# A change to a kernel

A Trainium2 kernel in raw Bass. Each change is traced through the code before it is run; then its result is given, and at the end why.

## The inputs

From the reference program:

~~~python
D_MODEL = 2048
BATCH = 1
SEQ = 256
DEPTH = 2
CHUNK = 64
N_A_LAYERS = DEPTH // 2
N_B_LAYERS = DEPTH - N_A_LAYERS
HG_KDIM = 128
HG_HEADS = D_MODEL // HG_KDIM
HG_VDIM = D_MODEL // HG_HEADS
HG_FDIM = HG_HEADS * HG_KDIM
HG_BLOCK = CHUNK // 4
FOX_HDIM = 128
FOX_HEADS = D_MODEL // FOX_HDIM
Q_BLOCK = 128
FORGET_BIAS_INIT = 2.0
EPS = 1e-6
DEPTH_2 = 1
RNN_WIDTH = D_MODEL
RNN_BLOCKS = 16
CONV_WIDTH = 4
RG_C = 8.0
N_HEADS = 16
HEAD_DIM = D_MODEL // N_HEADS
KV_RANK = 512
IDX_HEADS = 16
IDX_DIM = 64
TOPK_MAX = 256
PEER_HEADS = 8
PEER_KEYS = 128
PEER_EXPERTS = PEER_KEYS * PEER_KEYS
PEER_QDIM = 256
PEER_TOPK = 16
PEER_CHUNK = 128
SPLITS = (RNN_WIDTH, N_HEADS * HEAD_DIM, KV_RANK, IDX_HEADS * IDX_DIM, IDX_DIM, IDX_HEADS, D_MODEL, D_MODEL)
IN_WIDTH = sum(SPLITS)
_drawn_inputs = setup_inputs
def setup_inputs(seed=0):
    out = dict(first_inputs(seed))
    for name, value in second_inputs(seed + 1).items():
        if name != "x":
            out[name + "_2"] = value
    return out
def setup_inputs(seed=0):
    import zlib
    import numpy as np
    out = dict(_drawn_inputs(seed))
    spreads = {}
    factors = {'k_norm_w': 3.372,
     'b_q_norm_w': 3.721,
     'b_out_norm_w': 2.962,
     'rg_ba_2': 19.397,
     'rg_bx_2': 11.483,
     'kv_norm_g_2': 4.129,
     'idx_ln_g_2': 3.333,
     'idx_ln_b_2': 5.631,
     'conv_b_2': 3.027,
     'norm_ffn_g_2': 3.403}
    for name, (base, spread) in spreads.items():
        noise = np.random.default_rng([zlib.crc32(name.encode()), seed]).standard_normal(out[name].shape)
        drawn = base * np.exp(spread * noise) if base else spread * noise
        out[name] = __import__('jax').numpy.asarray(drawn.astype(out[name].dtype))
    for name, factor in factors.items():
        out[name] = (out[name] * factor).astype(out[name].dtype)
    return out
~~~

## The kernel

This version passes the check below. Parts that the changes do not touch are left out, as marked.

~~~python
from contextlib import ExitStack
import concourse.bass as bass
from concourse import mybir
ALU = mybir.AluOpType
ACT = mybir.ActivationFunctionType
AX = mybir.AxisListType
F32 = mybir.dt.float32
F32R = mybir.dt.float32r
I32 = mybir.dt.int32
U32 = mybir.dt.uint32
ds = bass.ds
P = 128
D = 2048
T = 256
KC = D // P
NT = T // P
HEADS = 16
PAIRS = HEADS // 2
G = 2 * P
W2 = 2 * T
EPS = 1e-6
HD_SCALE = float(P) ** -0.5
LEVELS = 7
SC = P + T
NEG = -1e30
TAKEN = -3.3e38
KV_RANK = 512
RC = KV_RANK // P
IDX_HEADS = 16
IDX_DIM = 64
TOPK = min(256, T // 4)
RG_C = 8.0
PEER_HEADS = 8
PEER_TOPK = 16
SLOTS_PER_TOKEN = PEER_HEADS * PEER_TOPK
BJ = 32
BLOCKS = P // BJ
TG = T // BJ
FH = KC // 2
PRM = {}
# ... lines 41 to 48 left out
NPRM = PRM["idx_b"] + 1
UNITS = {"A": 64, "OA": 16, "FG": 1, "F": 64, "OF": 16, "X": 13, "C": 64, "OC": 16, "Q": 16,
         "U0": 32, "U1": 32, "V0": 32, "U2": 32, "V1": 32, "U3": 32, "V2": 32, "V3": 32}
BASE = {}
# ... lines 53 to 56 left out
ALL_UNITS = _n
PEER_ORDER = [(_k[0], int(_k[1])) for _k in UNITS if _k[0] in "UV"]
PER_PAIR = 8
RAW = 4
NORM_AT = {"A": 0, "F": 1, "C": 2, "Q": 3}
SPLIT_AT = {"A": 0, "F": 8, "C": 24, "Q": 32}
MIX_AT = {"A": 0, "F": PAIRS, "C": 2 * PAIRS}
def past_zero(value):
    return not isinstance(value, int) or value > 0
def unit(i, c, per_unit, more):
    return i * (PER_PAIR * per_unit) + (c * per_unit + more)
def program(nc, x_fm, prm_h, f_bias_h, w_in_a, w_out_a, w_fgate, w_kv, w_in_b, w_out_b, w_latent, w_ikey, w_iquery, w_in_c,
            rg_wa, rg_wx, w_uk, w_uv, w_out_c, w_q, keys1, keys2, peer_u, peer_v, out):
    ctx = ExitStack()
    with ctx:
        def sb_in(stack, name, shape, dt=F32):
            return stack.enter_context(nc.sbuf_tensor(name, shape, dt))
        def sem(name):
            return ctx.enter_context(nc.semaphore(name))
        def sb(name, shape, dt=F32):
            return sb_in(ctx, name, shape, dt)
# ... lines 78 to 99 left out
        B = [ctx.enter_context(nc.psum_tensor(f"bank{b}", [P, 512], F32)) for b in range(8)]
        w_loaded = [sem(f"w_loaded{s}") for s in range(RAW)]
        hi_ready = sem("hi_ready")
        lo_ready = sem("lo_ready")
        mm_done = sem("mm_done")
# ... lines 105 to 124 left out
        def per_stage(stage, names):
            return {n: sem(f"{stage}_{n}") for n in names.split()}
# ... lines 127 to 136 left out
        sQ = per_stage("Q", "keys_in kt_done kt_ready qp_ready sc_done sc_ready sub_ready gexp_ready routed rt_done "
                            "ghi_ready slots_ready z_read pairs_ready g_done g_read gated ah_ready al_ready x_added "
                            "zsq_ready zss_done zrs_ready y_ready stored")
        m = ExitStack()
# ... lines 141 to 143 left out
        QL = [sb_in(m, f"QL{n}", [P, W2]) for n in range(LEVELS + 1)]
        KL = [sb_in(m, f"KL{n}", [P, W2]) for n in range(LEVELS + 1)]
        TL = [sb_in(m, f"TL{n}", [P, W2 >> n]) for n in range(LEVELS)]
        lmask = sb_in(m, "lmask", [P, LEVELS, P // 2])
        AT = sb_in(m, "AT", [P, 2 * NT, P])
# ... lines 149 to 177 left out
        probT_f = sb_in(m, "probT_f", [P, 2, SC])
        fz = [(prob_f if n < 3 else probT_f)[0:HEADS, :, :].rearrange("p a b -> p (a b)")[:, (n % 3) * T:(n % 3 + 1) * T]
              for n in range(5)]
        nmax_f = sb_in(m, "nmax_f", [P, 4])
# ... lines 182 to 261 left out
        def col(name, j):
            return prm[:, ds(j + PRM[name], 1)] if not isinstance(j, int) else prm[:, PRM[name] + j:PRM[name] + j + 1]
        def chunk(t, j, n=1):
            return t[:, ds(j, n), :].rearrange("p k t -> p (k t)")
        def halves(t, h):
            return t.rearrange("p (b two r) -> p b two r", two=2, r=h)
        def over(t, n):
            return t.unsqueeze(2).broadcast_to([P, t.shape[1], n])
        block = ctx.enter_context(nc.Block())
        @block.sync
        def _(eng):
            def load(i, c, src):
                if past_zero(unit(i, c, 2, 2 - 2 * RAW)):
                    eng.wait_ge(lo_ready, unit(i, c, 2, 2 - 2 * RAW))
                    eng.sem_inc(sp_passed, 1)
                eng.dma_start(raw[:, c % RAW, :], src).then_inc(w_loaded[c % RAW], 16)
            def one(w, n):
                return w[ds(n, 1)].rearrange("o p n -> p (o n)")
            def pairs(stage, sources, more=None):
                def body(i):
                    for r, (w, at) in enumerate(sources):
                        for j in range(2):
                            load(i, BASE[stage] + 2 * r + j, one(w, i * 2 + (at + j)))
                        if r == 1 and more is not None:
                            more(i)
                body(0)
                with eng.Fori(1, PAIRS) as i:
                    body(i)
            def row(stage, w, n, first=0):
                for c in range(n):
                    load(0, BASE[stage] + first + c, one(w, c))
# ... lines 293 to 304 left out
            def small(i):
                if past_zero(i * 2):
                    eng.wait_ge(sC["kv_done"], i * 2)
                    eng.sem_inc(sp_passed, 1)
                else:
                    eng.wait_ge(sX["relu_used"], IDX_HEADS)
                for j in range(2):
                    eng.dma_start(uk[:, j], w_uk[ds(i * 2 + j, 1)].rearrange("h (c p) d -> p (h c) d", p=P)).then_inc(sC["small_in"], 16)
                    eng.dma_start(uv[:, :, j], w_uv[ds(i * 2 + j, 1)].rearrange("h (c p) d -> p (h c) d", p=P)).then_inc(sC["small_in"], 16)
                for dst, src in ((wa, rg_wa), (wx, rg_wx)):
                    eng.dma_start(dst[:, :, :], src[ds(i * 2, 2)].rearrange("n c d -> c n d")).then_inc(sC["small_in"], 16)
# ... lines 316 to 321 left out
            def block_of(name, table, b):
                with eng.Fori(0, BJ // PER_PAIR) as i:
                    for c in range(PER_PAIR):
                        load(i, BASE[f"{name}{b}"] + c, one(table, i * PER_PAIR + (b * BJ + c)))
            for name, b in PEER_ORDER:
                block_of(name, peer_u if name == "U" else peer_v, b)
            for c in range(FH):
                eng.wait_ge(sQ["y_ready"], c + 1)
# ... lines 330 to 332 left out
        def _(eng):
# ... lines 334 to 358 left out
            def low_part(i, c):
                for half in range(2):
                    k = slice(half * KC // 2, (half + 1) * KC // 2)
                    eng.wait_ge(hi_ready, i * (2 * RAW) + (2 * c + half + 1))
                    eng.tensor_tensor(wl[c % 2][:, k, :], raw[:, c % RAW, :].rearrange("p (k n) -> p k n", k=KC)[:, k, :],
                                      wh[c % 2][:, k, :].bitcast(F32), ALU.subtract).then_inc(lo_ready, 1)
            with eng.Fori(0, ALL_UNITS // RAW) as i:
                for c in range(RAW):
                    low_part(i, c)
# ... lines 368 to 370 left out
        def _(eng):
            def product(i, c, out, high, low, fresh=None):
                h_, l_ = wh[c % 2], wl[c % 2]
                for half in range(2):
                    eng.wait_ge(lo_ready, unit(i, c, 2, half + 1))
                    for k in range(half * KC // 2, (half + 1) * KC // 2):
                        if fresh is not None and k % 2 == 0:
                            eng.wait_ge(fresh[0], fresh[1] + k // 2 + 1)
                        eng.matmul(out, h_[:, k, :], high[:, k, :], start=(k == 0), stop=False)
                        eng.matmul(out, h_[:, k, :], low[:, k, :], start=False, stop=False)
                        last = eng.matmul(out, l_[:, k, :], high[:, k, :], start=False, stop=(k == KC - 1))
                    last.then_inc(mm_done, 1)
            def project(stage, s, i, high, low, fresh=None):
                for j in range(2):
                    product(i, BASE[stage] + 2 * s + j, B[s][:, j * T:(j + 1) * T], high, low, fresh if j == 0 else None)
            def product_tok(i, c, out, high, low, n=P, fresh=None):
                h_, l_ = wh[c % 2], wl[c % 2]
                for half in range(2):
                    eng.wait_ge(lo_ready, unit(i, c, 2, half + 1))
                    for k in range(half * KC // 2, (half + 1) * KC // 2):
                        if fresh is not None and k % 2 == 0:
                            eng.wait_ge(fresh[0], fresh[1] + k // 2 + 1)
                        for t in range(NT):
                            tt = slice(t * P, (t + 1) * P)
                            eng.matmul(out[t], high[:, k, tt], h_[:, k, 0:n], start=(k == 0 and t == 0), stop=False,
                                       skip_group_check=True)
                            eng.matmul(out[t], high[:, k, tt], l_[:, k, 0:n], start=False, stop=False, skip_group_check=True)
# ... lines 398 to 400 left out
            def project_tok(stage, s, i, high, low):
                for j in range(2):
                    product_tok(i, BASE[stage] + 2 * s + j, [B[s][:, t * G + j * P:t * G + (j + 1) * P] for t in range(NT)],
                                high, low)
            def norm_sum(name, g):
                eng.wait_ge(sq_ready, 8 * NORM_AT[name] + g + 1)
                for c in range(2):
                    last = eng.matmul(B[4][:, 0:T], ones[:, :], sq[:, g % 2, c * T:(c + 1) * T],
                                      start=(g == 0 and c == 0), stop=(g == KC // 2 - 1 and c == 1))
                last.then_inc(ss_done, 1)
            def out_projection(stage, mixer, name):
                for g in range(KC // 2):
                    if g >= 4:
                        eng.wait_ge(x_ready, 8 * (NORM_AT[name] - 1) + g - 3)
                    for j in range(2):
                        product(0, BASE[stage] + 2 * g + j, B[g % 4][:, j * T:(j + 1) * T], hh, hl,
                                (ol_ready, MIX_AT[mixer]) if g == 0 and j == 0 else None)
                    if g >= 1:
                        norm_sum(name, g - 1)
                norm_sum(name, KC // 2 - 1)
            def pair_loop(body):
                body(0, True)
                with eng.Fori(1, PAIRS) as i:
                    body(i, False)
            def head_sum(bank, src, done):
                eng.matmul(B[bank][:, :], ones[:, :], src[:, :], start=True, stop=True).then_inc(done, 1)
            def transpose_probs(prob, done):
                for j in range(2):
                    for a in range(3):
                        last = eng.transpose(B[6 + j][:, a * P:(a + 1) * P], prob[:, j, a * P:(a + 1) * P], ident[:, :])
                    last.then_inc(done, 1)
            def weigh_values(bank, v, probT, done):
                for j in range(2):
                    c = slice(j * P, (j + 1) * P)
                    o = j * T
                    eng.matmul(B[bank][:, o:o + P], v[:, 0, c], probT[:, j, 0:P], start=True, stop=True)
                    eng.matmul(B[bank][:, o + P:o + T], v[:, 0, c], probT[:, j, P:2 * P], start=True, stop=False)
                    last = eng.matmul(B[bank][:, o + P:o + T], v[:, 1, c], probT[:, j, 2 * P:3 * P], start=False, stop=True)
                last.then_inc(done, 1)
# ... lines 440 to 443 left out
            def a_values(i):
                eng.wait_ge(s["at_ready"], i + 1)
                eng.wait_ge(s["v_ready"], i + 1)
                for j in range(2):
                    c = slice(j * P, (j + 1) * P)
                    eng.matmul(B[4][:, j * T:j * T + P], v_a[:, 0, c], AT[:, 2 * j, :], start=True, stop=True)
                    eng.matmul(B[4][:, j * T + P:(j + 1) * T], v_a[:, 0, c], AToff[:, j, :], start=True, stop=False)
                    last = eng.matmul(B[4][:, j * T + P:(j + 1) * T], v_a[:, 1, c], AT[:, 2 * j + 1, :], start=False, stop=True)
                last.then_inc(s["o_done"], 1)
            def a_norm(i):
                eng.wait_ge(s["osq_ready"], i + 1)
                head_sum(5, osq_a, s["oss_done"])
            def a_levels(i):
# ... lines 457 to 464 left out
                for l in range(LEVELS):
                    h = 1 << l
                    bank, at = (B[5 + l // 2], (l % 2) * T) if l < 6 else (B[3], 0)
                    if l == 6:
                        eng.wait_ge(s["gate_read"], i + 1)
# ... lines 470 to 476 left out
            def a_body(i, first):
                if past_zero(i):
                    eng.wait_ge(s["fz_read"], i)
                project("A", 0, i, hh, hl, (hl_ready, SPLIT_AT["A"]) if first else None)
                if not first:
                    a_values(i - 1)
# ... lines 483 to 505 left out
            def f_transpose(i):
                eng.wait_ge(s["p_ready"], i + 1)
                transpose_probs(prob_f, s["pt_done"])
            def f_values(i):
                eng.wait_ge(s["pt_ready"], i + 1)
                eng.wait_ge(s["v_ready"], i + 1)
                weigh_values(5, v_f, probT_f, s["o_done"])
            def f_norm(i):
                eng.wait_ge(s["osq_ready"], i + 1)
                head_sum(6, osq_f, s["oss_done"])
            def f_body(i, first):
# ... lines 517 to 521 left out
                if past_zero(i):
                    eng.wait_ge(s["qn_ready"], i)
                project("F", 1, i, hh, hl, (hl_ready, SPLIT_AT["F"] + 8) if first else None)
                eng.wait_ge(s["ksq_ready"], i + 1)
                if past_zero(i):
# ... lines 527 to 562 left out
            for c in range(RC):
                product(0, u + c, B[c // 2][:, (c % 2) * T:(c % 2 + 1) * T], hh, hl, (hl_ready, SPLIT_AT["C"]) if c == 0 else None)
            product_tok(0, u + RC, [B[2][:, t * (IDX_DIM + IDX_HEADS):(t + 1) * (IDX_DIM + IDX_HEADS)] for t in range(NT)],
                        hh, hl, IDX_DIM + IDX_HEADS)
# ... lines 567 to 583 left out
            for g in range(4):
                bank = 3 if g % 2 == 0 else 0
                if g == 1:
                    eng.wait_ge(s["ckv_read"], 1)
# ... lines 588 to 604 left out
            def c_transpose(i):
                eng.wait_ge(s["p_ready"], i + 1)
                transpose_probs(prob_c, s["pt_done"])
            def c_values(i):
                eng.wait_ge(s["pt_ready"], i + 1)
                eng.wait_ge(s["v_ready"], i + 1)
                weigh_values(6, v_c, probT_c, s["o_done"])
            def c_body(i, first):
                if past_zero(i):
                    eng.wait_ge(s["xr_read"], i)
                project("C", 0, i, hh, hl)
                if not first:
                    c_transpose(i - 1)
                if past_zero(i):
                    eng.wait_ge(s["q_ready"], i)
                project("C", 1, i, hh, hl)
                eng.wait_ge(s["small_in"], (i + 1) * 96)
                eng.wait_ge(s["xc_ready"], i + 1)
                if past_zero(i):
                    eng.wait_ge(s["kT_ready"], i)
                    eng.wait_ge(s["v_ready"], i)
                for n, w in enumerate((wa, wx)):
                    for j in range(2):
                        last = eng.matmul(B[4 + n][:, j * T:(j + 1) * T], w[:, j, :], xc[:, j, :], start=True, stop=True)
                last.then_inc(s["rg_done"], 1)
                if not first:
                    c_values(i - 1)
                if past_zero(i):
                    eng.wait_ge(s["mix_ready"], i)
                project("C", 2, i, hh, hl)
                eng.wait_ge(s["ri_read"], i + 1)
                for j in range(2):
                    for c in range(RC):
                        last = eng.matmul(B[4][:, j * T:(j + 1) * T], uk[:, j, c, :], ckvT[:, c, :],
                                          start=(c == 0), stop=(c == RC - 1))
                last.then_inc(s["kv_done"], 1)
                for t in range(NT):
                    for c in range(RC):
                        last = eng.matmul(B[5][:, t * G:(t + 1) * G], ckvT[:, c, t * P:(t + 1) * P],
                                          uv[:, c].rearrange("p h d -> p (h d)"), start=(c == 0), stop=(c == RC - 1))
                last.then_inc(s["kv_done"], 1)
                if past_zero(i):
                    eng.wait_ge(s["asig_ready"], i)
                project("C", 3, i, hh, hl)
                eng.wait_ge(s["kT_ready"], i + 1)
                eng.wait_ge(s["q_ready"], i + 1)
                if past_zero(i):
                    eng.wait_ge(s["o_read"], i)
                for j in range(2):
                    for t in range(NT):
                        n = (t + 1) * P
                        last = eng.matmul(B[6 + j][:, t * P:t * P + n], qT_c[:, j, t * P:(t + 1) * P], kT_c[:, j, 0:n],
                                          start=True, stop=True)
                    last.then_inc(s["s_done"], 1)
            pair_loop(c_body)
            c_transpose(PAIRS - 1)
            c_values(PAIRS - 1)
            out_projection("OC", "C", "Q")
            s = sQ
            eng.wait_ge(s["keys_in"], 32)
            for n in range(2):
                last = eng.transpose(B[6][:, n * P:(n + 1) * P], keys[:, n, :], ident[:, :])
            last.then_inc(s["kt_done"], 1)
            def key_scores(g):
                eng.wait_ge(s["qp_ready"], g + 1)
                if g == 0:
                    eng.wait_ge(s["kt_ready"], 1)
                if past_zero(g - 1):
                    eng.wait_ge(s["sc_ready"], g - 1)
                for t in range(NT):
                    for n in range(2):
                        last = eng.matmul(B[4 + g % 2][:, (2 * t + n) * P:(2 * t + n + 1) * P],
                                          qp[:, g % 2, n, t * P:(t + 1) * P], keysT[:, n, :], start=True, stop=True)
                last.then_inc(s["sc_done"], 1)
            for g in range(PEER_HEADS):
                if past_zero(g - 3):
                    eng.wait_ge(s["qp_ready"], g - 3)
                for j in range(2):
                    product(0, BASE["Q"] + 2 * g + j, B[g % 4][:, j * T:(j + 1) * T], hh, hl,
                            (hl_ready, SPLIT_AT["Q"]) if g == 0 and j == 0 else None)
                if g >= 1:
                    key_scores(g - 1)
            key_scores(PEER_HEADS - 1)
            def spread(b, i, c):
                n = i * PER_PAIR + (b * BJ + c)
                eng.wait_ge(s["pairs_ready"], n + 1)
                if past_zero(n - 1):
                    eng.wait_ge(s["g_read"], n - 1)
                for t in range(TG):
                    last = eng.matmul(B[6 + c % 2][:, t * 2 * BJ:(t + 1) * 2 * BJ], hot_a[c % 2][:, t, :],
                                      gates_b[c % 2][:, t].rearrange("p n b -> p (n b)"), start=True, stop=True)
                last.then_inc(s["g_done"], 1)
            def dots(b, i, c):
                n = i * PER_PAIR + (b * BJ + c)
                if past_zero(n - 1):
                    eng.wait_ge(s["z_read"], n - 1)
                product(i, BASE[f"U{b}"] + c, B[4 + c % 2][:, 0:T], hh, hl)
            def u_block(b):
                def body(i):
                    for c in range(PER_PAIR):
                        if b == 0 and c < 2 and isinstance(i, int):
                            eng.wait_ge(s["sc_ready"], PEER_HEADS - 1 + c)
                        dots(b, i, c)
                        if b >= 1:
                            spread(b - 1, i, c)
                body(0)
                with eng.Fori(1, BJ // PER_PAIR) as i:
                    body(i)
            def v_block(b):
                with eng.Fori(0, 2) as f:
                    for c in range(BJ // 2):
                        k0_ = BASE[f"V{b}"] + c
                        eng.wait_ge(s["al_ready"], f * (BJ // 2) + (b * BJ + c + 1))
                        for j in range(2):
                            eng.wait_ge(lo_ready, unit(f * 2, k0_, 2, j + 1))
                            for k in range(FH):
                                if c == 0 and j == 0 and k % 2 == 0 and b >= 1:
                                    eng.wait_ge(s["x_added"], f * 4 + (8 * b - 4 + k // 2 + 1))
                                o = B[k // 2][:, (k % 2) * T:(k % 2 + 1) * T]
                                h_, l_ = wh[k0_ % 2][:, j * FH + k, :], wl[k0_ % 2][:, j * FH + k, :]
                                final = c == BJ // 2 - 1 and j == 1
                                eng.matmul(o, h_, ah[c % 2][:, j, :], start=(c == 0 and j == 0 and k % 2 == 0), stop=False,
                                           skip_group_check=True)
                                eng.matmul(o, h_, al[c % 2][:, j, :], start=False, stop=False, skip_group_check=True)
                                last = eng.matmul(o, l_, ah[c % 2][:, j, :], start=False, stop=final, skip_group_check=True)
                            last.then_inc(mm_done, 1)
                        if b == BLOCKS - 2:
                            spread(BLOCKS - 1, f * 2, c)
            u_block(0)
            eng.wait_ge(s["routed"], 1)
            for t in range(NT):
                for n in range(2):
                    eng.transpose(B[6 + t][:, n * P:(n + 1) * P], place[:, t, n, :], ident[:, :])
                last = eng.transpose(B[6 + t][:, 2 * P:3 * P], tops[:, t].rearrange("p h k -> p (h k)"), ident[:, :])
            last.then_inc(s["rt_done"], 1)
            eng.wait_ge(s["slots_ready"], 1)
            u_block(1)
            v_block(0)
            u_block(2)
            v_block(1)
            u_block(3)
            v_block(2)
            v_block(3)
            for g in range(FH):
                eng.wait_ge(s["zsq_ready"], g + 1)
                for c in range(2):
                    last = eng.matmul(B[4][:, 0:T], ones[:, :], zsq[:, g % 2, c * T:(c + 1) * T],
                                      start=(g == 0 and c == 0), stop=(g == FH - 1 and c == 1))
                last.then_inc(s["zss_done"], 1)
        @block.scalar
        def _(eng):
            def rsqrt(out, src, scale):
                eng.activation(out, src, ACT.Ln, bias=eps[0:out.shape[0], 0:1], scale=scale)
                eng.drain()
                return eng.activation(out, out, ACT.Exp, scale=-0.5)
            def high_part(i, c):
                eng.wait_ge(w_loaded[c % RAW], i * (PER_PAIR // RAW * 16) + (c // RAW + 1) * 16)
                for half in range(2):
                    k = slice(half * KC // 2, (half + 1) * KC // 2)
                    if past_zero(unit(i, c, 2, half - 3)):
                        eng.wait_ge(mm_done, unit(i, c, 2, half - 3))
                    eng.activation(wh[c % 2][:, k, :], raw[:, c % RAW, :].rearrange("p (k n) -> p k n", k=KC)[:, k, :],
                                   ACT.Copy).then_inc(hi_ready, 1)
            def square_chunks(name, g):
                n = 8 * NORM_AT[name]
                if name != "A":
                    eng.wait_ge(x_ready, n - 8 + g + 1)
                if past_zero(g - 1):
                    eng.wait_ge(ss_done, n + g - 1)
                eng.activation(sq[:, g % 2, :], chunk(xT, 2 * g, 2), ACT.Square).then_inc(sq_ready, 1)
            def stream_norm(name, outs):
                eng.wait_ge(ss_done, 8 * (NORM_AT[name] + 1))
                rsqrt(rstd[:, :], B[4][:, 0:T], 1.0 / D).then_inc(rstd_ready, 1)
                for n, dst in enumerate(outs):
                    for g in range(KC // 2):
                        eng.wait_ge(hf_ready, SPLIT_AT[name] + 8 * n + g + 1)
                        eng.activation(chunk(dst, 2 * g, 2), chunk(oT, 2 * g, 2), ACT.Copy).then_inc(hh_ready, 1)
            def outputs_high(name, first, count):
                eng.wait_ge(mm_done, 2 * (BASE[name] + 64))
                for c in range(first, first + count):
                    eng.wait_ge(mixed, MIX_AT[name] + c + 1)
                    eng.activation(chunk(hh, 2 * c, 2), chunk(oT, 2 * c, 2), ACT.Copy).then_inc(oh_ready, 1)
            def after(stage, i, c):
                return unit(i, BASE[stage] + c, 2, 2)
            def out_stage(stage, name):
                for g in range(KC // 2):
                    high_part(0, BASE[stage] + 2 * g + 2)
                    high_part(0, BASE[stage] + 2 * g + 3)
                    square_chunks(name, g)
            def pair_loop(body):
                body(0, True)
                with eng.Fori(1, PAIRS) as i:
                    body(i, False)
            eng.wait_ge(consts_ready, 1)
            eng.wait_ge(x_in, 64)
            for g in range(KC // 2):
                square_chunks("A", g)
            eng.wait_ge(lb_e_ready, 1)
            eng.activation(sp[:, 1, :], sp[:, 0, :], ACT.Exp).then_inc(lb_e_ready, 1)
            eng.wait_ge(lam_e_ready, 1)
            eng.activation(sp[:, 5, :], sp[:, 4, :], ACT.Exp, scale=-1.0).then_inc(lam_e_ready, 1)
            eng.wait_ge(lam_w_ready, 1)
            eng.activation(sp[:, 7, :], sp[:, 6, :], ACT.Ln).then_inc(lam_l_ready, 1)
            high_part(0, 0)
            high_part(0, 1)
            stream_norm("A", [hh])
            s = sA
            def a_body(i, first):
                high_part(i, 2)
                eng.wait_ge(mm_done, after("A", i, 1))
                if past_zero(i):
                    eng.wait_ge(s["f_ready"], i)
                eng.activation(f0[:, :], B[0][:, :], ACT.Sigmoid)
                eng.activation(k0[:, :], B[0][:, :], ACT.Sigmoid, scale=-1.0).then_inc(s["fz_read"], 1)
                high_part(i, 3)
                if not first:
                    eng.wait_ge(s["o_done"], i)
                    eng.activation(osq_a[:, :], B[4][:, :], ACT.Square).then_inc(s["osq_ready"], 1)
                high_part(i, 4)
                eng.wait_ge(mm_done, after("A", i, 3))
                if past_zero(i):
                    eng.wait_ge(s["lv_done"], i)
                eng.activation(q_a[:, :], B[1][:, :], ACT.Copy).then_inc(s["qz_ready"], 1)
                high_part(i, 5)
                if not first:
                    a_rstd(i - 1)
                high_part(i, 6)
                eng.wait_ge(mm_done, after("A", i, 5))
                if past_zero(i):
# ... lines 834 to 842 left out
            def a_rstd(i):
                eng.wait_ge(s["oss_done"], i + 1)
                if past_zero(i):
                    eng.wait_ge(s["o_read"], i)
                rsqrt(ors_a[:, :], B[5][:, :], 1.0 / P).then_inc(s["ors_ready"], 1)
# ... lines 848 to 863 left out
            def softmax_exp(s, i, prob, nmax, rsum):
                eng.wait_ge(s["nmax_ready"], i + 1)
                for j in range(2):
                    for t in range(NT):
                        p = prob[:, j, t * P:t * P + (t + 1) * P]
                        last = eng.activation(p, p, ACT.Exp, bias=nmax[:, 2 * j + t:2 * j + t + 1],
                                              accum_out=rsum[:, 2 * j + t:2 * j + t + 1])
                last.then_inc(s["e_done"], 1)
            def copy_probs(s, i, probT):
                if past_zero(i):
                    eng.wait_ge(s["o_done"], i)
                for j in range(2):
                    eng.wait_ge(s["pt_done"], i * 2 + j + 1)
                    last = eng.activation(probT[:, j, :], B[6 + j][:, 0:SC], ACT.Copy)
                last.then_inc(s["pt_ready"], 1)
            def f_square_out(i):
                eng.wait_ge(s["o_done"], i + 1)
                eng.activation(osq_f[:, :], B[5][:, :], ACT.Square).then_inc(s["osq_ready"], 1)
            def f_rstd_out(i):
                eng.wait_ge(s["oss_done"], i + 1)
                if past_zero(i):
                    eng.wait_ge(s["o_read"], i)
                rsqrt(ors_f[:, :], B[6][:, :], 1.0 / P).then_inc(s["ors_ready"], 1)
# ... lines 887 to 950 left out
            def index_relu(g):
                for q in range(4):
                    n = 4 * g + q
                    eng.wait_ge(s["rel_done"], n + 1)
                    if past_zero(n - 3):
                        eng.wait_ge(s["relu_used"], n - 3)
                    eng.activation(relu[:, n % 4, :], B[6 + n % 2][:, 0:SC], ACT.Relu).then_inc(s["relu_ready"], 1)
            for g in range(4):
                high_part(0, u + RC + 1 + 2 * g + 2)
                high_part(0, u + RC + 1 + 2 * g + 3)
                eng.wait_ge(mm_done, 2 * (u + RC + 1 + 2 * g + 2))
                eng.activation(qi[:, g % 2, :], B[3 if g % 2 == 0 else 0][:, :], ACT.Copy,
                               scale=float(IDX_DIM) ** -0.5).then_inc(s["qi_ready"], 1)
                if g >= 1:
# ... lines 965 to 1019 left out
            def evacuate(g):
                high_part(0, BASE["Q"] + 2 * g + 2)
                high_part(0, BASE["Q"] + 2 * g + 3)
                eng.wait_ge(mm_done, 2 * (BASE["Q"] + 2 * g + 2))
                if past_zero(g - 1):
                    eng.wait_ge(s["sc_done"], g - 1)
                eng.activation(qp[:, g % 2, :, :].rearrange("p n t -> p (n t)"), B[g % 4][:, :], ACT.Copy).then_inc(s["qp_ready"], 1)
            def keep_scores(g):
                eng.wait_ge(s["sc_done"], g + 1)
                eng.activation(S12[:, :, g, :], B[4 + g % 2][:, :].rearrange("p (t n) -> p t n", t=NT), ACT.Copy).then_inc(s["sc_ready"], 1)
# ... lines 1030 to 1034 left out
            def gate_exp(tile):
                eng.wait_ge(s["sub_ready"], tile + 1)
                t_ = tops[:, tile].rearrange("p h k -> p (h k)")
                eng.activation(t_, t_, ACT.Exp).then_inc(s["gexp_ready"], 1)
            def gelus(b, i):
                for c in range(PER_PAIR):
                    high_part(i, BASE[f"U{b}"] + c + 2)
                    eng.wait_ge(mm_done, unit(i, BASE[f"U{b}"] + c, 2, 2))
                    eng.activation(acts[b % 2][:, 0, ds(i * PER_PAIR + c, 1), :].rearrange("p o t -> p (o t)"),
                                   B[4 + c % 2][:, 0:T], ACT.Gelu).then_inc(s["z_read"], 1)
            def act_high(b, f, c):
                eng.wait_ge(mm_done, unit(f * 2, BASE[f"V{b}"] + c, 2, -2))
                eng.activation(ah[c % 2][:, :, :], acts[b % 2][:, 0, 2 * c:2 * c + 2, :], ACT.Copy).then_inc(s["ah_ready"], 1)
            def v_highs(b):
                eng.wait_ge(s["gated"], (b + 1) * BJ)
                def half(f, highs):
                    act_high(b, f, 0)
                    act_high(b, f, 1)
                    for c in range(BJ // 2):
                        if c < highs:
                            high_part(f * 2, BASE[f"V{b}"] + c + 2)
                        if c < BJ // 2 - 2:
                            act_high(b, f, c + 2)
                if b < BLOCKS - 1:
                    with eng.Fori(0, 2) as f:
                        half(f, BJ // 2)
                else:
                    half(0, BJ // 2)
                    half(1, BJ // 2 - 2)
            with eng.Fori(0, 3) as i:
                gelus(0, i)
            gate_exp(0)
# ... lines 1067 to 1072 left out
            for name, b in PEER_ORDER[1:]:
                if name == "U":
                    with eng.Fori(0, BJ // PER_PAIR) as i:
                        gelus(b, i)
                else:
                    v_highs(b)
            for g in range(FH):
                eng.wait_ge(s["x_added"], 8 * BLOCKS - 8 + g + 1)
                if past_zero(g - 1):
                    eng.wait_ge(s["zss_done"], g - 1)
# ... lines 1083 to 1086 left out
        def _(eng):
# ... lines 1088 to 1101 left out
            def outputs_low(name, first, count):
                for c in range(first, first + count):
                    eng.wait_ge(oh_ready, MIX_AT[name] + c + 1)
                    eng.tensor_tensor(chunk(hl, 2 * c, 2), chunk(oT, 2 * c, 2), chunk(hh, 2 * c, 2).bitcast(F32),
                                      ALU.subtract).then_inc(ol_ready, 1)
            def add_to_stream(stage, name):
                for g in range(KC // 2):
                    eng.wait_ge(mm_done, 2 * (BASE[stage] + 2 * g + 2))
                    eng.tensor_tensor(chunk(xT, 2 * g, 2), B[g % 4][:, :], chunk(xT, 2 * g, 2), ALU.add).then_inc(x_ready, 1)
            def pair_loop(body):
                body(0, True)
                with eng.Fori(1, PAIRS) as i:
                    body(i, False)
            eng.wait_ge(params_in, 16)
# ... lines 1116 to 1156 left out
            def decays(i):
# ... lines 1158 to 1168 left out
                for l in range(LEVELS):
# ... lines 1170 to 1177 left out
                    if l < LEVELS - 1:
                        eng.tensor_tensor(TL[l + 1][:, :], seg[:, :, 0], seg[:, :, 1], ALU.mult)
                        eng.drain()
                    else:
                        last.then_inc(s["f_ready"], 1)
            def gated_out(s, i, bank, ors, on, gate, weight, name):
                eng.wait_ge(s["ors_ready"], i + 1)
                eng.tensor_tensor(on[:, :], B[bank][:, :], ors[:, :], ALU.mult).then_inc(s["o_read"], 1)
                eng.drain()
                for j in range(2):
                    a = slice(j * T, (j + 1) * T)
                    last = eng.scalar_tensor_tensor(out=chunk(oT, i * 2 + j), in0=on[:, a], scalar=col(weight, i * 2 + j),
                                                    in1=gate[:, a], op0=ALU.mult, op1=ALU.mult)
                last.then_inc(mixed, 1)
                eng.drain()
            def a_masks(i):
# ... lines 1194 to 1199 left out
                for l in range(LEVELS):
                    h, nb = 1 << l, P >> (l + 1)
                    bank, at = (B[5 + l // 2], (l % 2) * T) if l < 6 else (B[3], 0)
                    dst = AT[:, :, :].rearrange("p n (b two r) -> p n b two r", two=2, r=h)[:, :, :, 1, :]
                    mask = lmask[:, l, :].bitcast(U32).rearrange("p (b r) -> p b r", r=h)
# ... lines 1205 to 1210 left out
            def a_body(i, first):
                decays(i)
                if not first:
                    gated_out(s, i - 1, 4, ors_a, on_a, gate_a, "a_onorm", "A")
                eng.wait_ge(s["sig_ready"], i + 1)
                eng.tensor_tensor(gate_a[:, :], B[3][:, :], sig_a[:, :], ALU.mult).then_inc(s["gate_read"], 1)
                a_masks(i)
# ... lines 1218 to 1322 left out
            eng.drain()
            with eng.Fori(0, TOPK // 8) as _:
                for t in range(NT):
                    eng.max(top8[:, t, :], iscore[:, t * P:t * P + (t + 1) * P])
# ... lines 1327 to 1336 left out
            def c_tail(i):
                eng.wait_ge(s["o_done"], i + 1)
                eng.wait_ge(s["asig_ready"], i + 1)
                eng.tensor_tensor(on_c[:, :], B[6][:, :], asig[:, :], ALU.mult).then_inc(s["o_read"], 1)
                eng.drain()
                eng.tensor_tensor(chunk(oT, i * 2, 2), on_c[:, :], mixr[:, :], ALU.add).then_inc(mixed, 1)
# ... lines 1343 to 1393 left out
                eng.drain()
                for n in range(len(src)):
                    eng.max(vals[n][:, 8:16], scratch[n])
                eng.drain()
                for n in range(len(src)):
                    eng.max_index(inds[n][:, 8:16], vals[n][:, 8:16], scratch[n])
                eng.drain()
            def route(h):
                eng.wait_ge(s["sc_ready"], h + 1)
                for n in range(4):
                    eng.tensor_copy(work[n][:, :], S12[:, n // 2, ds(h, 1), (n % 2) * P:(n % 2 + 1) * P].rearrange("p o k -> p (o k)"))
                eng.drain()
                top16([vtop[:, n, :] for n in range(4)], [itop[:, n, :] for n in range(4)], [w[:, :] for w in work],
                      [w[:, :] for w in rest])
                k = [P, PEER_TOPK, PEER_TOPK]
                eng.tensor_copy(itopf[:, :, :], itop[:, :, :])
                for t in range(NT):
                    eng.tensor_tensor(cand[:, t].rearrange("p (a b) -> p a b", a=PEER_TOPK), vtop[:, 2 * t, :].unsqueeze(2).broadcast_to(k),
                                      vtop[:, 2 * t + 1, :].unsqueeze(1).broadcast_to(k), ALU.add)
                eng.drain()
                top16([ctop[:, t, :] for t in range(NT)], [cpos[:, t, :] for t in range(NT)], [cand[:, t, :] for t in range(NT)], cand2)
                eng.tensor_scalar(cab[:, :, 0, :], cpos[:, :, :], 4, None, ALU.logical_shift_right)
                eng.tensor_scalar(cab[:, :, 1, :], cpos[:, :, :], PEER_TOPK - 1, None, ALU.bitwise_and)
                eng.drain()
                eng.tensor_copy(cabf[:, :, :, :], cab[:, :, :, :])
                eng.drain()
                for n in range(4):
                    eng.tensor_tensor(onehot[:, n], cabf[:, n // 2, n % 2, :].unsqueeze(2).broadcast_to(k),
                                      iota[:, 0:PEER_TOPK].unsqueeze(1).broadcast_to(k), ALU.is_equal)
                eng.drain()
                for n in range(4):
                    eng.tensor_tensor(onehot[:, n], onehot[:, n], itopf[:, n, :].unsqueeze(1).broadcast_to(k), ALU.mult)
                eng.drain()
                eng.tensor_reduce(epart[:, :, :], onehot[:, :], AX.X, ALU.add)
                eng.drain()
                for n in range(4):
                    eng.tensor_copy(place[:, n // 2, n % 2, ds(h * PEER_TOPK, PEER_TOPK)], epart[:, n, :])
                eng.tensor_copy(tops[:, :, ds(h, 1), :].rearrange("p t o k -> p t (o k)"), ctop[:, :, :])
                eng.drain()
            def gates(tile):
                k = [P, PEER_HEADS, PEER_TOPK]
                t_ = tops[:, tile]
                eng.tensor_copy(gsum[:, 0, :], t_[:, :, 0])
                eng.drain()
                eng.tensor_tensor(t_, t_, gsum[:, 0, :].unsqueeze(2).broadcast_to(k), ALU.subtract).then_inc(s["sub_ready"], 1)
                eng.wait_ge(s["gexp_ready"], tile + 1)
                eng.tensor_reduce(gsum[:, 0, :], t_, AX.X, ALU.add)
                eng.drain()
                eng.reciprocal(gsum[:, 1, :], gsum[:, 0, :])
                eng.drain()
                eng.tensor_tensor(t_, t_, gsum[:, 1, :].unsqueeze(2).broadcast_to(k), ALU.mult)
                eng.drain()
            def hot_rows(b, i, c):
                n = i * PER_PAIR + (b * BJ + c)
                if past_zero(n - 1):
                    eng.wait_ge(s["g_done"], n - 1)
                tt = ds(i * (PER_PAIR * TG) + c * TG, TG)
                ka, kb = [P, TG, P], [P, TG, BJ]
                eng.tensor_tensor(hot_b[:, :, :], slotT[:, 1, tt].unsqueeze(2).broadcast_to(kb),
                                  iota[:, b * BJ:(b + 1) * BJ].unsqueeze(1).broadcast_to(kb), ALU.is_equal)
                eng.tensor_tensor(hot_a[c % 2][:, :, :], slotT[:, 0, tt].unsqueeze(2).broadcast_to(ka),
                                  iota[:, :].unsqueeze(1).broadcast_to(ka), ALU.is_equal)
            def gate_rows(b, i, c):
                tt = ds(i * (PER_PAIR * TG) + c * TG, TG)
                k = [P, TG, 2, BJ]
                eng.tensor_tensor(gates_b[c % 2][:, :, :, :], hot_b[:, :, :].unsqueeze(2).broadcast_to(k),
                                  gT[:, tt, :].bitcast(F32).unsqueeze(3).broadcast_to(k), ALU.mult).then_inc(s["pairs_ready"], 1)
            def gate(b, i, c, after=None):
                n = i * PER_PAIR + (b * BJ + c)
                eng.wait_ge(s["g_done"], n + 1)
                two = B[6 + c % 2][:, :].rearrange("p (t n b) -> p t n b", n=2, b=BJ)
                eng.tensor_copy(gsums[:, :, :], two[:, :, 0, :])
                if after is not None:
                    hot_rows(*after)
                eng.drain()
                eng.tensor_tensor(gsums[:, :, :], two[:, :, 1, :], gsums[:, :, :], ALU.add).then_inc(s["g_read"], 1)
                if after is not None:
                    gate_rows(*after)
                eng.drain()
                part = acts[b % 2][:, 0, :, ds(i * (PER_PAIR * TG) + c * TG, TG)]
                eng.tensor_tensor(part, gsums[:, :, :].rearrange("p t b -> p b t"), part, ALU.mult).then_inc(s["gated"], 1)
                eng.drain()
            def gate_turns(b):
                eng.wait_ge(s["z_read"], (b + 1) * BJ)
                last_turn = BJ // PER_PAIR - 1
                with eng.Fori(0, last_turn) as i:
                    for c in range(PER_PAIR):
                        gate(b, i, c, (b, i, c + 2))
                for c in range(PER_PAIR):
                    gate(b, last_turn, c, (b, last_turn, c + 2) if c < PER_PAIR - 2 else (b + 1, 0, c + 2 - PER_PAIR))
            def act_low(b, f, c):
                eng.wait_ge(s["ah_ready"], f * (BJ // 2) + (b * BJ + c + 1))
                eng.tensor_tensor(al[c % 2][:, :, :], acts[b % 2][:, 0, 2 * c:2 * c + 2, :], ah[c % 2][:, :, :].bitcast(F32),
                                  ALU.subtract).then_inc(s["al_ready"], 1)
            def add_experts(b, f):
                eng.wait_ge(mm_done, unit(f * 2, BASE[f"V{b}"] + BJ // 2 - 1, 2, 2))
                for n in range(4):
                    c_ = chunk(xT, f * FH + 2 * n, 2)
                    eng.tensor_tensor(c_, B[n][:, :], c_, ALU.add).then_inc(s["x_added"], 1)
            def v_turns(b):
                with eng.Fori(0, 2) as f:
                    for c in range(BJ // 2):
                        act_low(b, f, c)
                    add_experts(b, f)
            with eng.Fori(0, PEER_HEADS) as h:
                route(h)
            for t in range(NT):
                gates(t)
            eng.drain().then_inc(s["routed"], 1)
            eng.wait_ge(s["ghi_ready"], 1)
            for t in range(NT):
                tt = slice(t * P, (t + 1) * P)
                eng.tensor_copy(slotT[:, :, tt], B[6 + t][:, 0:2 * P].rearrange("p (n k) -> p n k", n=2))
                eng.tensor_tensor(gT[:, tt, 1], B[6 + t][:, 2 * P:3 * P], gT[:, tt, 0].bitcast(F32), ALU.subtract)
            eng.drain().then_inc(s["slots_ready"], 1)
            for c in range(2):
                hot_rows(0, 0, c)
                eng.drain()
                gate_rows(0, 0, c)
                eng.drain()
            gate_turns(0)
            v_turns(0)
            gate_turns(1)
            v_turns(1)
            gate_turns(2)
            b = BLOCKS - 2
            eng.wait_ge(s["z_read"], BLOCKS * BJ)
            for f in range(2):
                for c in range(BJ // 2):
                    act_low(b, f, c)
                    n = f * (BJ // 2) + c
                    gate(b + 1, 0, n, (b + 1, 0, n + 2) if n + 2 < BJ else None)
                add_experts(b, f)
            v_turns(3)
            eng.wait_ge(s["zrs_ready"], 1)
            for g in range(FH):
                for c in (2 * g, 2 * g + 1):
                    last = eng.scalar_tensor_tensor(out=y[:, c, :], in0=xT[:, c, :], scalar=col("fin", c), in1=rstd[:, :],
                                                    op0=ALU.mult, op1=ALU.mult)
                last.then_inc(s["y_ready"], 1)
def kernel(**inputs):
    import numpy as np
    import concourse.bacc as bacc
    from concourse.bass_utils import run_bass_kernel_spmd
    a = {k: np.asarray(v) for k, v in inputs.items()}
    def units(w):
        n = -(-w.shape[1] // P)
        w = np.pad(w, ((0, 0), (0, n * P - w.shape[1])))
        return w.reshape(KC, P, n, P).transpose(2, 1, 0, 3).reshape(n, P, KC * P)
    def wide(v):
        return np.reshape(v, (KC, P)).T
    pack = [wide(a[n][0]) for n in ("a_norm_w", "a_lb_logits", "a_out_norm_w")]
    pack += [wide(a["kv_norm_w"]), wide(a["b_norm_w"][0]), wide(a["b_out_norm_w"][0]), wide(a["norm_mix_g_2"][0])]
    pack += [wide(a["conv_w_2"][0, n]) for n in range(4)]
    pack += [wide(a[n][0]) for n in ("conv_b_2", "rg_ba_2", "rg_bx_2", "rg_lambda_2", "norm_ffn_g_2")] + [wide(a["norm_final_g_2"])]
    pack += [a["k_norm_w"].reshape(P, 1), a["b_q_norm_w"].reshape(P, 1), a["kv_norm_g_2"].reshape(RC, P).T]
    pack += [np.concatenate([a[n][0], a[n][0]]).reshape(P, 1) for n in ("idx_ln_g_2", "idx_ln_b_2")]
    w_c = a["w_in_2"][0]
    i_q = 2 * D + KV_RANK
    i_k = i_q + IDX_HEADS * IDX_DIM
    i_g = i_k + IDX_DIM + IDX_HEADS
    arrays = {
        "x_fm": a["x"][0].T.reshape(KC, P, T).transpose(1, 0, 2),
        "prm_h": np.concatenate(pack, axis=1),
        "f_bias_h": a["kv_f_bias"].reshape(HEADS, 1),
        "w_in_a": units(a["a_w_in"][0]), "w_out_a": units(a["a_w_out"][0]),
        "w_fgate": units(a["kv_w"][:, 2 * D:]), "w_kv": units(a["kv_w"][:, 0:2 * D]),
        "w_in_b": units(a["b_w_in"][0]), "w_out_b": units(a["b_w_out"][0]),
        "w_latent": units(w_c[:, 2 * D:i_q]), "w_ikey": units(w_c[:, i_k:i_g]), "w_iquery": units(w_c[:, i_q:i_k]),
        "w_in_c": np.concatenate([units(w_c[:, c:c + D]) for c in (0, D, i_g, i_g + D)]),
        "rg_wa": a["rg_wa_2"][0], "rg_wx": a["rg_wx_2"][0],
        "w_uk": a["w_uk_2"][0], "w_uv": a["w_uv_2"][0], "w_out_c": units(a["w_o_2"][0]), "w_q": units(a["peer_wq_2"][0]),
        "keys1": a["peer_keys1_2"][0], "keys2": a["peer_keys2_2"][0],
        "peer_u": a["peer_u_2"][0].reshape(P, P, KC, P).transpose(1, 3, 2, 0).reshape(P, P, KC * P),
        "peer_v": a["peer_v_2"][0].reshape(P, BLOCKS, BJ // 2, 2, 2, D // 2).transpose(1, 4, 2, 0, 3, 5).reshape(P, P, D),
    }
    arrays = {k: np.ascontiguousarray(v) for k, v in arrays.items()}
    nc = bacc.Bacc("TRN2", target_bir_lowering=False, num_devices=1)
    aps = {k: nc.dram_tensor(k, v.shape, F32, kind="ExternalInput").ap() for k, v in arrays.items()}
    out = nc.dram_tensor("out", (P, KC, T), F32, kind="ExternalOutput").ap()
    program(nc, out=out, **aps)
    r = run_bass_kernel_spmd(nc, [arrays], core_ids=[0])
    return r.results[0]["out"].transpose(2, 1, 0).reshape(1, T, D)
~~~

## The check

Each version is built for the chip and then run in the instruction-level simulator with its race detector on. The run must end, and the outputs must be finite and agree with the reference within bounds. A version can fail by a data race, a semaphore race, a deadlock, NaN or inf, wrong values, a read of memory that it has not written, or a refusal by the build. The simulator fills memory that was never written with NaN and refuses most reads of bytes that still belong to an earlier tile.

## Change 1, to the kernel above

~~~diff
--- before.py
+++ after.py
@@ -711,14 +711,14 @@
                 with eng.Fori(1, BJ // PER_PAIR) as i:
                     body(i)
             def v_block(b):
-                with eng.Fori(0, 2) as f:
+                def half(f):
                     for c in range(BJ // 2):
                         k0_ = BASE[f"V{b}"] + c
                         eng.wait_ge(s["al_ready"], f * (BJ // 2) + (b * BJ + c + 1))
                         for j in range(2):
                             eng.wait_ge(lo_ready, unit(f * 2, k0_, 2, j + 1))
                             for k in range(FH):
-                                if c == 0 and j == 0 and k % 2 == 0 and b >= 1:
+                                if c == 0 and j == 0 and k % 2 == 0 and past_zero(f * 4 + (8 * b - 4 + k // 2 + 1)):
                                     eng.wait_ge(s["x_added"], f * 4 + (8 * b - 4 + k // 2 + 1))
                                 o = B[k // 2][:, (k % 2) * T:(k % 2 + 1) * T]
                                 h_, l_ = wh[k0_ % 2][:, j * FH + k, :], wl[k0_ % 2][:, j * FH + k, :]
@@ -730,6 +730,12 @@
                             last.then_inc(mm_done, 1)
                         if b == BLOCKS - 2:
                             spread(BLOCKS - 1, f * 2, c)
+                if b == 0:
+                    half(0)
+                    half(1)
+                else:
+                    with eng.Fori(0, 2) as f:
+                        half(f)
             u_block(0)
             eng.wait_ge(s["routed"], 1)
             for t in range(NT):
@@ -1491,10 +1497,17 @@
                     c_ = chunk(xT, f * FH + 2 * n, 2)
                     eng.tensor_tensor(c_, B[n][:, :], c_, ALU.add).then_inc(s["x_added"], 1)
             def v_turns(b):
-                with eng.Fori(0, 2) as f:
-                    for c in range(BJ // 2):
-                        act_low(b, f, c)
-                    add_experts(b, f)
+                gating = b == BLOCKS - 2
+                if gating:
+                    eng.wait_ge(s["z_read"], BLOCKS * BJ)
+                act_low(b, 0, 0)
+                for n in range(BJ):
+                    if n + 1 < BJ:
+                        act_low(b, (n + 1) // (BJ // 2), (n + 1) % (BJ // 2))
+                    if gating:
+                        gate(b + 1, 0, n, (b + 1, 0, n + 2) if n + 2 < BJ else None)
+                    if n % (BJ // 2) == BJ // 2 - 1:
+                        add_experts(b, n // (BJ // 2))
             with eng.Fori(0, PEER_HEADS) as h:
                 route(h)
             for t in range(NT):
@@ -1516,14 +1529,7 @@
             gate_turns(1)
             v_turns(1)
             gate_turns(2)
-            b = BLOCKS - 2
-            eng.wait_ge(s["z_read"], BLOCKS * BJ)
-            for f in range(2):
-                for c in range(BJ // 2):
-                    act_low(b, f, c)
-                    n = f * (BJ // 2) + c
-                    gate(b + 1, 0, n, (b + 1, 0, n + 2) if n + 2 < BJ else None)
-                add_experts(b, f)
+            v_turns(2)
             v_turns(3)
             eng.wait_ge(s["zrs_ready"], 1)
             for g in range(FH):
~~~

### Trace

1. The diff, hunk by hunk.
 - TensorE `v_block`: the `Fori` body becomes `half(f)`. The guard on the `x_added` wait changes from `b >= 1` to `past_zero(...)`. PSUM `B[0..3]`, semaphores `al_ready`, `lo_ready`, `x_added`, `mm_done`.
 - TensorE tail of `v_block`: `b == 0` calls `half(0)` and `half(1)` with integers; other blocks keep `Fori(0, 2)`.
 - VectorE `v_turns`: unrolled over n = 0..31, with `act_low` one step ahead of `gate` and `add_experts`. Buffers `al`, `ah`, `acts`, `xT`, banks 0-3 and 6-7.
 - VectorE main line: the inline block for b = 2 becomes `v_turns(2)`, with its `z_read` wait moved inside.

2. Wait values in `v_block`, from `f * 4 + (8 * b - 4 + k // 2 + 1)`.
 - b=0, f=0: -3, -2, -1, 0. All are integers not above zero, so no wait.
 - b=0, f=1: 1, 2, 3, 4 for banks 0..3.
 - b=1: f is a loop value, so `past_zero` is True; 5..8 at f=0, 9..12 at f=1.
 - b=3: 21..24, then 25..28.
 `add_experts` increments `x_added` four times per half, in bank order, so half h of the sequence (h = 2b + f) waits for 4(h-1)+1 .. 4h. That is exactly the read of the same bank in the previous half.

3. Was the added wait at b=0, f=1 needed? Formerly `act_low(0,1,0)` followed `add_experts(0,0)` in VectorE order, so `al_ready` 17 stood behind the bank reads. Now `act_low(0,1,0)` is issued at n=15, before `add_experts(0, 0)`, so `al_ready` no longer covers them. The new waits of 1..4 do. Each precedes the `start` matmul into its bank at c=0, j=0, even k; the odd k shares that bank and follows. A TensorE write to bank 0 beside a VectorE read of bank 1 touches different banks, which the Trainium skill (PSUM) allows.

4. Does b=0, f=0 lack a wait it needs for banks 0-3? Their previous readers are the `evacuate` activations of stage Q. `key_scores(7)` waited `qp_ready` for 8, all evacuations, earlier on TensorE. Closed.

5. `al` and `ah` with the lookahead. `act_low` of step n+1 overwrites `al[(n+1) % 2]`, last read by unit n-1. It waits `ah_ready` for n+2 within the block; that increment comes from `act_high` of n+1, which waits `mm_done` for `unit(..., 2, -2)`: 2u-2 with u the unit number, meaning unit u-2, or n-1, has finished both halves.
 - First trip: `act_low(b,0,0)` and `act_low(b,0,1)` run back to back. `act_high` of step 1 waits 2·(BASE+1)-2 = 2·BASE, every unit before the block. Both `al` slots are free.
 - Middle, n=15: step 16 has c=0, slot 0; its `act_high` waits unit 14. Slot 0's last reader was unit 14.
 - Last, n=30: step 31 needs unit 29. At n=31 the guard `n + 1 < BJ` skips.
 Conversely, `act_high` of step c+2 overwrites `ah` only after unit c, which waited `al_ready` from the `act_low` that read that slot. Both directions close.

6. Can `act_low` ahead of `add_experts` deadlock at the half boundary? At n=15 VectorE waits for `act_high(b, 1, 0)`. ScalarE reaches it after `high_part` of steps 16 and 17; the latter's second half waits 2u-2, so unit 15 must be done. Unit 15 needs `act_low` of 15, issued at n=14, plus its `lo_ready`, whose producers do not wait on this VectorE position. Unit 15 therefore finishes, `act_high` 16 runs, `act_low` 16 runs, and `add_experts(b,0)` finds `mm_done` for unit 15. TensorE's unit 16 then gets `x_added`. `act_high` 17 waits only unit 15. No cycle.

7. Block b=2 adds `gate(3, 0, n, ...)`. TensorE order is unit n, `spread` n, unit n+1. VectorE order is `act_low` n+1, `gate` n.
 - n=0: `act_low` 1 needs only earlier units. `gate` 0 waits `g_done` 97, from spread 0. Spread 0 needs `pairs_ready` 97, supplied with 98 by the last two turns of `gate_turns(2)`, and `g_read` 95.
 - n=8: `act_low` 9 needs unit 7, which comes after spread 6. Spread 6 needs pairs 6 (published in gate 4) and the `g_read` of gate 4. Both are past. Gate 8 then needs spread 8, whose pairs came from gate 6, and unit 8, whose `act_low` ran at n=7.
 - n=15: `act_low` 16 needs unit 15 through step 6, preceded by spread 14 with pairs from gate 12. Gate 15 follows spread 15; `add_experts(2,0)` follows.
 - n=16: `act_low` 17 needs unit 15; gate 16 needs spread 16, after unit 16, which needs `x_added` 17..20. `add_experts(2,0)` supplied these at n=15.
 - n=31: no lookahead; gate 31 waits `g_done` 128, then `add_experts(2,1)`.
 The arguments of `gate` equal the removed ones, n = 0..31 with i = 0.

8. Shared bytes in that interleaving. `act_low(2, ...)` reads `acts[0]`; `gate(3, ...)` reads and writes `acts[1]`. The Trainium skill (VectorE) warns that same-engine read-after-write needs more than queue order: each `gate` ends in `eng.drain()`, and `act_low` reads none of `gsums`, `hot_b` or `gates_b`. The `z_read` wait for 128 still precedes all gates of block 3; ScalarE reaches 128 in U3 before `v_highs(2)`, and U3's matmuls precede V2, so that wait is reachable. ScalarE's `v_highs(3)` waits `gated` 128, completed at n=31.

9. Other neighbours.
 - `xT` chunks: `add_experts(3,1)` rereads chunks written by `add_experts(2,1)`. The earlier write raises `x_added` to 24, TensorE waits 21..24 at V3's start, and VectorE later waits `mm_done` from V3. Ordered by semaphores.
 - `acts[0]` rewritten by `gelus(2)`: it waits `mm_done` of U2 units, after all V0 units, each of which waited `al_ready`. So every `act_low(0)` read is finished.
 - First `act_low(0,0,0)`: `gate_turns(0)` ends in a drain, and `gated` 32 gates `act_high`.
 - After V0, `gate_turns(1)` waits `z_read` 64, given by U1 before V0. `add_experts(0,1)` needs unit 31, whose `act_low` was issued at n=30; ScalarE's look-ahead `high_part` into U2 needs only units 30 and 31.

10. Python and legality. Integer f works in `unit`, `ds` and `chunk`; the former b=2 code already passed integers on VectorE. In `v_block`, `spread(BLOCKS - 1, f * 2, c)` runs only for b=2, still inside `Fori`. The removed `b = BLOCKS - 2` has no later printed use. No operand shape, dtype or buffer changes.

11. Weighing. The riskiest new access is TensorE's `start` matmul at b=0, f=1 into `B[0]`, now that `al_ready` 17 precedes `add_experts(0,0)`. The line that closes it is `eng.wait_ge(s["x_added"], f * 4 + (8 * b - 4 + k // 2 + 1))` under the new `past_zero` guard. The lookahead has no cycle and both slot reuses are ordered. No fault was found; the forecast is a pass.

Verdict before the run: it passes the check (chance of passing: 94 in 100).

### Result

The version passed the check.

## Why change 1 passed

A near version failed with a data race:

~~~text
PsumBankConflict: PSUM bank conflict (core 0): PE WRITE(bank0) and the earlier DVE READ(bank0) both use PSUM bank 0, partitions 0-31, and nothing orders them: the earlier instruction is DVE instruction #1930 and engine PE is only synchronized with DVE instructions through #1929.
Prior Instruction I-21536 : DVE TensorTensor wait:S[mm_done]>=700 out=[dt.float32@xT_set:[[4096, 128], [1, 512]]] in=[dt.float32@bank0_set:[[512, 128], [1, 512]], dt.float32@xT_set:[[4096, 128], [1, 512]]] op=AluOpType.add  update:S[Q_x_added]++1
[cut]
~~~

From that version to this one:

~~~diff
--- before.py
+++ after.py
@@ -712,5 +712,5 @@
                     body(i)
             def v_block(b):
-                with eng.Fori(0, 2) as f:
+                def half(f):
                     for c in range(BJ // 2):
                         k0_ = BASE[f"V{b}"] + c
@@ -719,5 +719,5 @@
                             eng.wait_ge(lo_ready, unit(f * 2, k0_, 2, j + 1))
                             for k in range(FH):
-                                if c == 0 and j == 0 and k % 2 == 0 and b >= 1:
+                                if c == 0 and j == 0 and k % 2 == 0 and past_zero(f * 4 + (8 * b - 4 + k // 2 + 1)):
                                     eng.wait_ge(s["x_added"], f * 4 + (8 * b - 4 + k // 2 + 1))
                                 o = B[k // 2][:, (k % 2) * T:(k % 2 + 1) * T]
@@ -731,4 +731,10 @@
                         if b == BLOCKS - 2:
                             spread(BLOCKS - 1, f * 2, c)
+                if b == 0:
+                    half(0)
+                    half(1)
+                else:
+                    with eng.Fori(0, 2) as f:
+                        half(f)
             u_block(0)
             eng.wait_ge(s["routed"], 1)
~~~

The place most easily broken is the boundary between the two halves of `v_block(0)`. `act_low(0, 1, 0)` now runs at n=15, before `add_experts(0, 0)`, so `al_ready` 17 no longer shows that VectorE has read banks 0-3. In the kernel before the change, that `act_low` followed the four bank reads in VectorE order, and this protected `start` at f=1.

What keeps it right is `past_zero(f * 4 + (8 * b - 4 + k // 2 + 1))` with integer f at b=0. The values are -3..0 at f=0, so no wait is made, and 1..4 at f=1, one per bank.

The near version kept `b >= 1`, so block 0 never waited on `x_added`. Its message shows the gap. The prior instruction is the `ALU.add` reading bank 0 after `mm_done` 700. With the printed unit counts taken consecutively, V0 starts at 334, and 2·334 + 32 = 700 is `add_experts(0, 0)`. TensorE was ordered only through #1929, very likely `act_low(0, 1, 0)`, and #1930 is the bank read itself.

The deciding rule comes from the message: a TensorE write and a VectorE read of one bank need an order. The Trainium skill's PSUM page states the same hazard for the chip. Blocks 1 to 3 already had waits, 5..8 up to 25..28.

The trace in hindsight. The forecast was right. Step 3 decided it: it asked whether `al_ready` 17 still covered the bank reads, found that it does not, and closed the gap with waits 1..4. The near version's bank 0 conflict confirms that this was the live risk. Recounted, step 2's waits, step 5's slot reuse (steps 16 and 31 need units 14 and 29) and step 7's 97, 17..20 and 128 all hold. The pass settles, for the simulator, the lookahead deadlock doubts of steps 6 and 7 and the `xT` and `acts` ordering of steps 8 and 9. Some points lean on left-out lines, among them these: the unit order in steps 5 to 9 takes `BASE` as consecutive, and step 8's `z_read` 128 needs a fourth turn of `gelus(0, i)` that is not printed.

To carry over. When an instruction whose semaphore releases a consumer is moved ahead of reads on the same engine, check whether that semaphore was also the only proof that those reads had finished. If it was, check that a wait on the reads' own semaphore covers every iteration, including the first block's second half.
